# A change to a kernel

A Trainium2 kernel in raw Bass. Each change is traced through the code before it is run; then its result is given, and at the end why.

## The inputs

From the reference program:

~~~python
D_MODEL = 1024
BATCH = 1
SEQ = 512
DEPTH = 2
D_NSA = 512
D_LRU = 512
D_CONV = 512
D_MIX = D_NSA + D_LRU + D_CONV
HEAD_DIM = 64
N_HEADS = D_NSA // HEAD_DIM
N_KV = 2
N_REP = N_HEADS // N_KV
KV_W = N_KV * HEAD_DIM
L_CMP = 32
S_CMP = 16
CMP_HIDDEN = 256
L_SLC = 64
K_SEL = 16
WINDOW = 512
Q_BLOCK = 128
N_BRANCH = 3
ROPE_THETA = 10000.0
LRU_BLOCKS = 8
LRU_BLOCK_W = D_LRU // LRU_BLOCKS
LRU_CONV = 4
LRU_C = 8.0
CONV_K = 31
EPS = 1e-6
NEG = -1e30
FORCE = 1e4
COL_SIZES = (D_NSA, KV_W, KV_W, KV_W, KV_W, KV_W, KV_W, N_HEADS * N_BRANCH,
             D_NSA, D_LRU, D_LRU, D_CONV, D_CONV, D_CONV)
N_IN = D_NSA * 2 + KV_W * 6 + N_HEADS * N_BRANCH + D_LRU * 2 + D_CONV * 3
GRID_W = 64
MEM_LEN = 256
NEG_2 = -1e30
A_HEADS = 8
A_KV_HEADS = 2
B_HEADS = 8
B_KV_HEADS = 2
B_WINDOW = 128
C_HEADS = 8
C_Q_RANK = 256
C_KV_RANK = 128
C_NOPE = 64
C_ROPE = 32
C_V = 64
D_HEADS = 8
D_WIN_R = 8
D_WIN_C = 16
X_HEADS = 4
X_HEAD_DIM = 128
IN_AB = sum(AB_SIZES)
def setup_inputs(seed=0):
    out = dict(first_inputs(seed))
    for name, value in second_inputs(seed + 1).items():
        if name != "x":
            out[name + "_2"] = value
    return out
def setup_inputs(seed=0):
    import zlib
    import numpy as np
    out = dict(_drawn_inputs(seed))
    spreads = {}
    factors = {'norm_g': 3.485,
     'b_gate': 8.0,
     'cmp_pos': 8.0,
     'lru_b_a': 8.0,
     'lru_b_i': 8.0,
     'conv_dw_b': 3.587,
     'conv_ln_g': 6.511,
     'conv_ln_b': 7.163,
     'g_mix_2': 3.475,
     'g_qa_2': 8.0,
     'g_ka_2': 8.0,
     'sink_b_2': 64.0,
     'g_cq_2': 8.0,
     'g_ckv_2': 8.0,
     'rpb_d_2': 6.407,
     'g_xq_2': 7.287,
     'g_mem_2': 4.42}
    for name, (base, spread) in spreads.items():
        noise = np.random.default_rng([zlib.crc32(name.encode()), seed]).standard_normal(out[name].shape)
        drawn = base * np.exp(spread * noise) if base else spread * noise
        out[name] = __import__('jax').numpy.asarray(drawn.astype(out[name].dtype))
    for name, factor in factors.items():
        out[name] = (out[name] * factor).astype(out[name].dtype)
    return out
~~~

## The kernel

This version passes the check below. Parts that the changes do not touch are left out, as marked.

~~~python
from contextlib import ExitStack
import numpy as np
import concourse.bass as bass
from concourse import mybir
F32 = mybir.dt.float32
F32R = mybir.dt.float32r
I32 = mybir.dt.int32
ALU = mybir.AluOpType
ACT = mybir.ActivationFunctionType
AX = mybir.AxisListType
P = 128
T = 512
NT = T // P
D = 1024
DC = D // P
LAYERS = 2
HD = 64
# ... lines 18 to 21 left out
CONV_K = 31
# ... lines 23 to 32 left out
RAW_RING = 7
SPLIT_RING = 4
# ... lines 35 to 49 stand in the diff
HEAD_KINDS = ("q", "z_nsa", "qn", "qr")
class Strip:
    def __init__(self, part, kind, idx, weight, layer, col, chunks, operand, width=P, cols=T, twice=False, stat=None):
        self.part, self.kind, self.idx, self.weight, self.layer = part, kind, idx, weight, layer
        self.col, self.width, self.chunks, self.operand, self.cols = col, width, chunks, operand, cols
# ... lines 55 to 57 left out
        if kind in HEAD_KINDS:
            first = col - P * idx + HD * idx
            self.columns = np.concatenate([np.arange(first, first + HD), np.arange(first + 4 * HD, first + 5 * HD)])
class Piece:
    def __init__(self, at, k, m, w, strip):
        self.at, self.k, self.m, self.w, self.strip = at, k, m, w, strip
        self.whole = strip.whole
        self.pool = not self.whole and not (strip.part[0] in ("XK", "XV") and k)
def plan():
    strips = []
    def add(*a, **k):
# ... lines 69 to 75 stand in the diff
             ("z_nsa", 0), ("z_nsa", 1), ("z_nsa", 2), ("z_nsa", 3)]
        for kind, *i in b:
            if kind == "c":
                add(("B", l), "cmp1", tuple(i), "cmp_w1", (l, i[0]), P * i[1], 16, ("cmp", l, i[0]), cols=2 * N_CMP)
            elif kind == "d":
# ... lines 81 to 86 stand in the diff
            add(("OUT", l), "resid", c, "w_out", l, P * c, 12, ("mix", l), stat=("h1", l + 1) if l + 1 < LAYERS else ("h2", 0))
    for l in range(LAYERS):
# ... lines 89 to 120 left out
        for half in range(2):
# ... lines 122 to 128 left out
    at, pieces = 0, []
    for n, s in enumerate(strips):
        s.n, s.pieces = n, []
# ... lines 132 to 138 left out
def part_range(strips, part):
    ns = [s.n for s in strips if s.part == part]
    return range(ns[0], ns[-1] + 1)
# ... lines 142 to 149 left out
PARAM_AT = {}
# ... lines 151 to 166 left out
def build(nc, stream, x_in, mem_in, pos_in, par_in, const_in, extra_in, lruw_in, bias_in, out, counts):
    STRIPS, PIECES, _ = plan()
    new = {}
    first_pass = counts is None
    with ExitStack() as ctx:
# ... lines 172 to 178 left out
        def mark(topic, key=None, by=1):
            seen = new.setdefault(topic, {})
            seen["#"] = seen.get("#", 0) + by
            assert key is None or key not in seen, (topic, key)
            if key is not None:
                seen[key] = seen["#"]
            return sem(topic), by
        def after(topic, key=None):
            if key is None:
                return sem(topic), new[topic]["#"]
            if first_pass:
                return sem(topic), 1
            return sem(topic), counts[topic][key]
# ... lines 192 to 206 left out
        ybuf = sb("ybuf", [P, 12, T])
# ... lines 208 to 213 left out
        PAD = CONV_K - 1
        CONV_W = 4 * (PAD + T)
# ... lines 216 to 222 stand in the diff
        bank = [ctx.enter_context(nc.psum_tensor(f"bank{i}", [P, T], F32)) for i in range(8)]
        def C(name):
            a, w = CONST_AT[name]
            return consts[:, a:a + w]
        def PR(name, l=0, i=0, w=1):
            a, _ = PARAM_AT[(name, l)]
            return par[:, a + i:a + i + w]
# ... lines 230 to 253 left out
        def tiles(part):
# ... lines 255 to 281 left out
            elif kind in ("A2", "B2", "C2", "D2"):
                half = part[1]
                heads = range(8) if kind in ("A2", "B2") else range(4)
                for j in range(len(heads) // 2):
                    for i in range(NT):
                        for r in range(2):
# ... lines 288 to 312 left out
                            out.append(dict(q=q, k=k, nk=nk, mask=mask, scale=scale, sink=sink, gate=None, pv=pv,
                                            size=2, pos=r, width=HD, y=ybuf[:, yc, qs], chunks=[yc]))
# ... lines 315 to 337 left out
        u_lru, xc, lr, li, la, gb = tmp(0, T + 3), temp[:, T + 8:2 * T + 8], temp[:, 2 * T + 8:3 * T + 8], \
# ... lines 339 to 342 left out
        vraw = [tmp(4), tmp(5)]
        cmpf = temp[:, 6 * T:6 * T + 1024]
        hid = temp[:, 8 * T:8 * T + 124].rearrange("p (c n) -> p c n", c=2)
        vcr = temp[:, 8 * T + 124:8 * T + 186]
        kcr = temp[:, 8 * T + 186:8 * T + 248]
# ... lines 348 to 353 stand in the diff
        upb, actf = tmp(2), tmp(3)
        mstd = tmp(5, MEM)
# ... lines 356 to 371 left out
        UNITS = []
# ... lines 373 to 424 left out
        for i, step in enumerate(PROGRAM):
            if step[0] == "attend":
                FOLLOWS[step[1]] = next(part_range(STRIPS, st[1])[0] for st in PROGRAM[i:] if st[0] == "strips")
        TURNS = [s.n for s in STRIPS if s.kind in ("v_s", "v_w", "v", "vd", "ukv", "xv")]
# ... lines 429 to 451 stand in the diff
                PROGRAM[i] = ("end", ENDS)
                ENDS += 1
        def split_topic(p):
            return "weights_split_pool" if PIECES[p].pool else "weights_split"
        SLOT_OF, BEFORE_IN_SLOT, used = {}, {}, [None] * SPLIT_RING
        for p, q in enumerate(PIECES):
            if not q.whole:
# ... lines 459 to 464 stand in the diff
            return temp[:, (6 * T + MEM * h):(6 * T + MEM * h + MEM)]
        def mixed(name, k):
            return ybuf[:, mixed_chunk(name, k), :]
        def mixed_chunk(name, k):
            if name[0] == "mix":
                return (4, 0, 8)[k // 4] + k % 4
            return (k + 4) % 8 if name == ("mix2", 1) else k
        def extras(part):
            ex = {}
            def at(i, *stage):
                ex.setdefault(i, []).append(stage)
# ... lines 476 to 493 stand in the diff
                for k in range(4):
                    at(4 + k, "split", ("mix2", 0), k)
                for j in range(3):
                    at(8 * (j + 1) + 8, "split", ("mix2", 0), 4 + j)
# ... lines 498 to 542 left out
        def sums(t):
            at = 136 + t["size"] * (t["g"] % (SUMS // t["size"]))
# ... lines 545 to 571 left out
        def _(sp):
            sp.dma_start(par[:, :], par_in).then_inc(*mark("par_in", 0, 16))
            def load(p):
                q = PIECES[p]
                at, m, w = q.at, q.m, q.w
                if p >= RAW_RING:
                    last = p - RAW_RING
# ... lines 579 to 588 left out
            sp.dma_start(ybuf[:, 1, :].bitcast(I32), pos_in.partition_broadcast(P)).then_inc(*mark("pos_in", 0, 16))
            for p in range(STRIPS[2].pieces[0], len(PIECES)):
                load(p)
            for c in range(DC):
                sp.wait_ge(*after("y_out", c))
                sp.dma_start(out[P * c:P * c + P, :], ybuf[:, c, :]).then_inc(*mark("stored", c, 16))
            sp.wait_ge(*after("stored"))
        @block.tensor
        def _(pe):
# ... lines 598 to 601 left out
            def factor_sum(name):
                _, total, nt, at, _, _, _ = sums_of(name)
                if name == ("h1", 0):
                    pe.wait_ge(*after("const_in", 0))
                pe.wait_ge(*after("squares_added", (name, DC - 1)))
# ... lines 607 to 611 left out
            def factor_spread(name):
# ... lines 613 to 617 left out
                if name == ("h2", 0):
                    r = sums_of(("first", 0))[5]
# ... lines 620 to 631 stand in the diff
                    else:
                        pe.wait_ge(*after(split_topic(p), p))
                    for k in range(k0, k0 + m):
                        if k in between:
                            between[k]()
                        if fresh and s.operand[0] == "cmp":
                            pe.wait_ge(*after("cmp_blocks", s.operand[1:]))
                        elif fresh and s.operand[0] == "hid":
                            pe.wait_ge(*after("cmp_silu", (s.operand[1:], k)))
                        elif fresh:
                            pe.wait_ge(*after("operand", (s.operand, k)))
                        cols = slice((k - k0) * w, (k - k0) * w + w)
                        if s.whole:
                            ins = pe.matmul(dst, w_raw[:, p % RAW_RING, cols], whole_operand(s.operand, k), start=(k == 0), stop=(k == s.chunks - 1))
                        else:
                            j = SLOT_OF[p]
                            ins = three(dst, (w_hi[:, j, cols], w_lo[:, j, cols]), operand(s.operand, k), k == 0, k == s.chunks - 1)
                    ins.then_inc(*mark("weights_used", p))
            def side(n):
# ... lines 651 to 655 left out
                if s.n in TURNS:
                    src, _ = turn_src(s)
                    pe.wait_ge(*after("strip_taken", n))
# ... lines 659 to 663 left out
                if s.kind == "cmp2" and s.idx == 1:
                    pe.wait_ge(*after("strip_taken", n))
# ... lines 666 to 722 left out
            def attend(part):
                ts, between = ATT[part], extras(part)
                def scores(pair):
                    for t in pair:
# ... lines 727 to 733 stand in the diff
                            if x == 1:
                                ins.then_inc(*mark("scores", t["a"]))
                def turn(t):
# ... lines 737 to 739 left out
                        pe.wait_ge(*after("probs_copied", a - 2))
                    for b, (_, rows) in enumerate(t["pv"]):
# ... lines 742 to 750 stand in the diff
                                    stop=(branch == branches - 1 and last))
                    if last:
                        ins.then_inc(*mark("values", a))
# ... lines 754 to 761 stand in the diff
                            for t in pair:
                                value(t, b)
# ... lines 764 to 768 left out
                for i in range(len(ts) + OUT_LAG + 1):
                    if i % 2 == 0:
# ... lines 771 to 773 left out
                        if TURN_LAG <= s < len(pairs) + TURN_LAG:
                            for t in pairs[s - TURN_LAG]:
# ... lines 776 to 781 stand in the diff
                if kind in ("ln_sum", "ln_var"):
                    pe.wait_ge(*after("ln_added" if kind == "ln_sum" else "ln_squares", l))
                    for i in range(NT):
                        ins = pe.matmul(bank[0][:, i:i + 1], u_conv[:, 0, PAD + P * i:PAD + P * i + P], C("ones")[:, 0:1], start=True, stop=True)
                    ins.then_inc(*mark(kind, l))
                elif kind in ("ln_spread", "ln_spread_factor"):
                    pe.wait_ge(*after("ln_mean" if kind == "ln_spread" else "ln_factor", l))
                    f = LN_MEAN if kind == "ln_spread" else LN_R
# ... lines 790 to 794 left out
            def pe_end(k):
                pe.drain().then_inc(*mark("part_ended_pe", ("P", k)))
                pe.wait_ge(*after("part_ended_act", ("A", k)))
                pe.wait_ge(*after("part_ended", ("D", k)))
            seen = set()
            for step in PROGRAM:
                kind = step[0]
                if kind == "strips":
                    rng = part_range(STRIPS, step[1])
                    name = FACTOR.get(step[1])
                    for n in rng:
                        between = {}
                        if name is not None and n == rng[0] + 1:
                            between = {0: lambda: factor_sum(name), 3 * STRIPS[n].chunks // 4: lambda: factor_spread(name)}
# ... lines 809 to 820 left out
        def _(act):
            state = {"split": 0}
            def split_to(p_end):
                while state["split"] <= min(p_end, len(PIECES) - 1):
                    p = state["split"]
                    state["split"] += 1
                    if PIECES[p].whole:
                        continue
                    m, w, j = PIECES[p].m, PIECES[p].w, SLOT_OF[p]
                    act.wait_ge(*after(f"weights_in{p % RAW_RING}", p))
                    if BEFORE_IN_SLOT[p] is not None:
                        act.wait_ge(*after("weights_used", BEFORE_IN_SLOT[p]))
                    act.activation(w_hi[:, j, 0:m * w], w_raw[:, p % RAW_RING, 0:m * w], ACT.Copy
                                   ).then_inc(*mark("weights_high", p))
# ... lines 835 to 841 left out
            def norm(name, g, l, last):
                if name in LAST_USE:
                    act.wait_ge(*after("weights_used", last_of(LAST_USE[name])))
                for c in range(DC):
# ... lines 846 to 851 left out
                    else:
                        act.wait_ge(*after("strip_taken", SOURCE[name][c]))
# ... lines 854 to 866 left out
                act.wait_ge(*after("factor_spread", name))
                act.activation(mstd if name[0] == "mem" else rstd[:, :], bank[7][:, 0:P * nt], ACT.Copy).then_inc(*mark("factor_in", name))
# ... lines 869 to 876 stand in the diff
                    act.wait_ge(*after("strip_taken", n))
                    act.activation(gb, gb, ACT.Sigmoid).then_inc(*mark("glu_sig", n))
                elif k == "g":
                    act.wait_ge(*after("strip_taken", n))
                    act.activation(gsb, gsb, ACT.Sigmoid, bias=PR("b_gate", s.layer)[0:24, :]).then_inc(*mark("gates_sig", s.layer))
                elif k in ("qn", "kn", "cq", "ckv"):
                    act.wait_ge(*after("strip_taken", n))
# ... lines 884 to 886 left out
                elif k == "cmp1":
                    kv, c = s.idx
                    act.wait_ge(*after("strip_taken", n))
                    act.activation(hid[:, c, :], hid[:, c, :], ACT.Silu).then_inc(*mark("cmp_silu", (s.layer, c)))
                elif k == "pw2":
                    act.wait_ge(*after("strip_taken", n))
                    high(("mix", s.layer), 8 + s.idx, mixed(("mix", s.layer), 8 + s.idx))
                elif k == "resid" and s.stat is not None:
                    act.wait_ge(*after("strip_taken", n))
                    if s.stat == ("h2", 0):
                        x = x_t[:, s.idx, :]
                        square(("first", 0), s.idx, x)
                        act.wait_ge(*after("squares", (("first", 0), s.idx)))
                        act.activation(x, x, ACT.Copy, scale=PR("final_g", 0, s.idx)).then_inc(*mark("x_gained", s.idx))
# ... lines 901 to 908 left out
                elif k == "cmp2" and s.idx == 0:
                    act.wait_ge(*after("strip_taken", n))
                    act.activation(kc_hi[:, :, 0:N_CMP], kcr.rearrange("p (g n) -> p g n", g=2), ACT.Copy
                                   ).then_inc(*mark("kc_high", s.layer[0]))
                elif k in ("qd", "kd", "xq", "xk"):
                    act.wait_ge(*after("strip_taken", n))
# ... lines 915 to 944 left out
            def roped(n):
                s = STRIPS[n]
                for u in s.units:
                    dst = UNITS[u][1]
                    if isinstance(dst, int):
                        rows = 96 if s.kind == "uq" else P
                        act.wait_ge(*after("roped", u))
                        act.activation(side_hi[0:rows, dst, :], rr[0:rows, :], ACT.Copy).then_inc(*mark("roped_high", u))
# ... lines 953 to 955 left out
            def late(n):
# ... lines 957 to 961 left out
                if s.kind == "u_lru":
                    l, c = s.layer, s.idx
                    act.wait_ge(*after("lru_b2", (l, c)))
                    act.activation(lr, lr, ACT.Sqrt).then_inc(*mark("lru_root", (l, c)))
            def attend(part):
                ts, between = ATT[part], extras(part)
# ... lines 968 to 977 left out
                def copy(t):
                    a = t["a"]
                    act.wait_ge(*after("probs_turned", a))
                    if a >= PT_RING:
                        act.wait_ge(*after("values", a - PT_RING))
# ... lines 983 to 999 stand in the diff
                elif kind == "ln_silu":
                    act.wait_ge(*after("ln_scaled", (l, c)))
                    act.activation(acc[:, c, :], acc[:, c, :], ACT.Silu, scale=PR("ln_g", l, c), bias=PR("ln_b", l, c)
# ... lines 1003 to 1006 left out
            def split(name, k):
                g = Y_GROUP.get((name, mixed_chunk(name, k)))
                if g is not None:
                    act.wait_ge(*after("outputs_taken", g))
                high(name, k, mixed(name, k))
            def load_bias(half):
                act.dma_start(bias_t.rearrange("p h a b -> p (h a b)"), bias_in[half]).then_inc(*mark("bias_in", half, 16))
            def sines():
                act.wait_ge(*after("angles", 0))
                act.activation(sin_t[:, :], ybuf[:, 2, :], ACT.Sin).then_inc(*mark("sines", 0))
                act.activation(cos_t[:, :], ybuf[:, 3, :], ACT.Sin).then_inc(*mark("sines", 1))
            def act_end(k):
                act.drain().then_inc(*mark("part_ended_act", ("A", k)))
# ... lines 1020 to 1080 left out
        def _(dve):
            state = {"split": 0}
            def settle(ins):
                ins.then_inc(*mark("dve_step"))
                dve.wait_ge(*after("dve_step"))
            def split_to(p_end):
                while state["split"] <= min(p_end, len(PIECES) - 1):
                    p = state["split"]
                    state["split"] += 1
                    if PIECES[p].whole or PIECES[p].pool:
                        continue
                    n, j = PIECES[p].m * PIECES[p].w, SLOT_OF[p]
                    dve.wait_ge(*after("weights_high", p))
                    dve.tensor_tensor(w_lo[:, j, 0:n], w_raw[:, p % RAW_RING, 0:n], w_hi[:, j, 0:n].bitcast(F32), ALU.subtract
                                      ).then_inc(*mark("weights_split", p))
# ... lines 1096 to 1121 left out
            def factor(name):
                _, _, nt, at, v, r, t = sums_of(name)
                r1 = sums_of(("first", 0))[5]
                if name == ("h2", 0):
                    factor(("first", 0))
                    dve.wait_ge(*after("factor", ("first", 0)))
# ... lines 1128 to 1132 left out
                else:
                    dve.tensor_scalar(v, bank[7][:, at:at + nt], 1.0 / D, EPS, ALU.mult, ALU.add).then_inc(*mark("mean_square", name))
# ... lines 1135 to 1144 left out
            def scaled(n, dst, rows=P, factor=None):
                s = STRIPS[n]
                f = rstd if factor is None else factor
                return dve.tensor_tensor(dst, bank[n % 2][0:rows, 0:s.cols], f[0:rows, 0:s.cols], ALU.mult)
            def evac(n):
                s = STRIPS[n]
# ... lines 1151 to 1158 stand in the diff
                    scaled(n, u_lru[:, LRU_K - 1:]).then_inc(*mark("strip_taken", n))
                    dve.wait_ge(*after("strip_taken", n))
                    w = lambda j: PR("lru_conv_w", l, 4 * c + j)
                    settle(dve.tensor_scalar(xc, u_lru[:, 0:T], w(0), PR("lru_conv_b", l, c), ALU.mult, ALU.add))
# ... lines 1163 to 1167 left out
                elif k == "glu_b":
                    scaled(n, gb).then_inc(*mark("strip_taken", n))
                elif k == "glu_a":
                    l, c = s.layer, s.idx
                    u = u_conv[:, c, PAD:]
                    scaled(n, u).then_inc(*mark("strip_taken", n))
                    dve.wait_ge(*after("strip_taken", n))
# ... lines 1175 to 1177 left out
                elif k in ("q", "k_s", "k_w", "k_c", "qr", "kr", "krope"):
                    rows = 96 if k == "krope" else P
                    scaled(n, raw[n % 2][0:rows, :], rows).then_inc(*mark("strip_taken", n))
                elif k == "uq":
                    dve.tensor_copy(raw[n % 2][0:96, :], src[0:96, :]).then_inc(*mark("strip_taken", n))
                elif k in ("v_s", "v_w", "v", "vd"):
                    scaled(n, turn_src(s)[0]).then_inc(*mark("strip_taken", n))
                elif k == "v_c":
                    scaled(n, vcb).then_inc(*mark("strip_taken", n))
                elif k == "g":
                    scaled(n, gsb, 24).then_inc(*mark("strip_taken", n))
                elif k in ("qn", "kn", "cq", "ckv"):
                    scaled(n, HN(n)).then_inc(*mark("strip_taken", n))
                elif k == "cmp1":
                    dve.tensor_copy(hid[:, s.idx[1], :], src[:, 0:62]).then_inc(*mark("strip_taken", n))
                elif k == "cmp2":
                    l = s.layer[0]
                    if s.idx == 0:
                        dve.tensor_copy(kcr, src[:, 0:62]).then_inc(*mark("strip_taken", n))
# ... lines 1197 to 1204 left out
                        dve.tensor_copy(vcr, src[:, 0:62]).then_inc(*mark("strip_taken", n))
                elif k == "pw2":
                    c = 8 + s.idx
                    dve.tensor_tensor(ybuf[:, c, :], src[:, :], ybuf[:, c, :], ALU.mult).then_inc(*mark("strip_taken", n))
                elif k == "resid":
                    dve.tensor_tensor(x_t[:, s.idx, :], src[:, :], x_t[:, s.idx, :], ALU.add).then_inc(*mark("strip_taken", n))
# ... lines 1211 to 1220 left out
                    dve.tensor_copy(vraw4[:, i, :], src[:, :]).then_inc(*mark("strip_taken", n))
# ... lines 1222 to 1235 left out
            def head_factor(n):
                w, size, v, r, t = head_sums(n)
# ... lines 1238 to 1305 left out
            def rope(n):
                s = STRIPS[n]
                for u in s.units:
                    dst = UNITS[u][1]
# ... lines 1310 to 1328 left out
            def later(n):
                if STRIPS[n].kind in ("qn", "kn"):
                    rope(n)
                if STRIPS[n].kind == "u_lru":
# ... lines 1333 to 1341 stand in the diff
                    head_norm(n)
                if s.kind == "u_lru":
# ... lines 1344 to 1347 left out
                    dve.scalar_tensor_tensor(out=lr, in0=xc, scalar=1.0, in1=lr, op0=ALU.add, op1=ALU.mult).then_inc(*mark("lru_b2", (l, c)))
            def cmp_blocks(l, kv):
                if kv == 1:
                    dve.wait_ge(*after("weights_used", last_of(cmp_strip(l, 0, 1))))
                pos = PR("cmp_pos", l, 32 * kv, 32).rearrange("p (a k) -> p a k", a=2)
                dst = cmpf[:, 0:992].rearrange("p (k g n) -> p k g n", k=16, g=2)
# ... lines 1354 to 1362 left out
            def attend(part):
                ts, between = ATT[part], extras(part)
# ... lines 1365 to 1392 left out
                        ins = dve.tensor_scalar(e, e, total, None, ALU.mult)
                    ins.then_inc(*mark("probs", a))
# ... lines 1395 to 1401 stand in the diff
                        ins = dve.tensor_copy(t["y"], o if w == HD else o.rearrange("p (r q) -> p r q", r=2))
                    ins.then_inc(*mark("outputs_taken", g))
                for i in range(len(ts) + OUT_LAG + 1):
                    if i == OUT_LAG + 3:
                        split_to(last_of(FOLLOWS[part]))
                    if i < len(ts):
                        maxed(ts[i])
                    if NORM_LAG <= i < len(ts) + NORM_LAG:
# ... lines 1410 to 1424 stand in the diff
                elif kind == "ln_centre":
                    dve.wait_ge(*after("ln_spread", l))
                    dve.tensor_tensor(acc[:, c, :], acc[:, c, :], bank[0][:, :], ALU.subtract).then_inc(*mark("ln_centred", (l, c)))
                elif kind == "ln_factor":
                    dve.wait_ge(*after("ln_var", l))
# ... lines 1430 to 1435 left out
                    dve.tensor_tensor(LN_R, LN_R, LN_T, ALU.mult).then_inc(*mark("ln_factor", l))
                elif kind == "ln_scale":
                    dve.wait_ge(*after("ln_spread_factor", l))
                    dve.tensor_tensor(acc[:, c, :], acc[:, c, :], bank[0][:, :], ALU.mult).then_inc(*mark("ln_scaled", (l, c)))
                elif kind == "ln_split":
                    low(("un", l), c, acc[:, c, :])
            def dve_end(k):
                dve.drain().then_inc(*mark("part_ended", ("D", k)))
# ... lines 1444 to 1469 stand in the diff
                ang, k, r, rc = (ybuf[:, i, :] for i in range(4))
                settle(dve.tensor_copy(ang, k.bitcast(I32)))
# ... lines 1472 to 1483 left out
                half = float(np.float32(np.pi / 2))
# ... lines 1485 to 1554 left out
        def _(pool):
            def settle(ins):
                ins.then_inc(*mark("pool_step"))
                pool.wait_ge(*after("pool_step"))
# ... lines 1559 to 1568 left out
            def layer_norm(l):
                pool.wait_ge(*after("conv_taps", l))
                s = [u_conv[:, c, PAD:] for c in range(4)]
                pool.tensor_tensor(s[0], acc[:, 0, :], acc[:, 1, :], ALU.add).then_inc(*mark("ln_pool"))
                pool.tensor_tensor(s[1], acc[:, 2, :], acc[:, 3, :], ALU.add).then_inc(*mark("ln_pool"))
                pool.wait_ge(*after("ln_pool"))
                pool.tensor_tensor(s[0], s[0], s[1], ALU.add).then_inc(*mark("ln_added", l))
                for c in range(4):
                    pool.wait_ge(*after("ln_centred", (l, c)))
                    pool.tensor_tensor(s[c], acc[:, c, :], acc[:, c, :], ALU.mult).then_inc(*mark("ln_pool"))
                for a, b in ((0, 1), (2, 3), (0, 2)):
# ... lines 1580 to 1586 stand in the diff
                    pool.wait_ge(*after("weights_high", p))
                    pool.tensor_tensor(w_lo[:, j, 0:n], w_raw[:, p % RAW_RING, 0:n], w_hi[:, j, 0:n].bitcast(F32), ALU.subtract
                                       ).then_inc(*mark("weights_split_pool", p))
                if p == last_of(1):
# ... lines 1591 to 1594 left out
def shape_constants():
# ... lines 1596 to 1611 left out
    pos = np.arange(T)
# ... lines 1613 to 1629 left out
def pack_weights(a):
    strips, pieces, size = plan()
# ... lines 1632 to 1636 left out
    for s in strips:
        if isinstance(s.weight, tuple):
            name, half = s.weight
# ... lines 1640 to 1651 left out
def pack_params(a):
# ... lines 1653 to 1655 left out
    def put(name, l, v):
        at, w = PARAM_AT[(name, l)]
        out[:v.shape[0], at:at + w] = v
    for l in range(LAYERS):
# ... lines 1660 to 1664 left out
        pos = a["cmp_pos"][l].reshape(2, 16, 2, HD).transpose(3, 0, 2, 1).reshape(HD, 64)
# ... lines 1666 to 1714 left out
~~~

## The check

Each version is built for the chip and then run in the instruction-level simulator with its race detector on. The run must end, and the outputs must be finite and agree with the reference within bounds. A version can fail by a data race, a semaphore race, a deadlock, NaN or inf, wrong values, a read of memory that it has not written, or a refusal by the build. The simulator fills memory that was never written with NaN and refuses most reads of bytes that still belong to an earlier tile. The race detector takes semaphore waits and drains, with what follows from them, as order. Queue order serves between TensorE's matmuls and transposes, except in the row-tile case below; on another engine it does not order a compute instruction's write after an earlier compute instruction's read, whatever the distance. It also counts as data races, when nothing orders them, two engines on one PSUM bank and 32-partition quadrant, reads included; two matmuls from different row tiles of one tiling mode into one bank and quadrant; and two Pool instructions in which different Q7 cores both read or both write the same 16 partitions, the cores being counted from each operand's start partition. A wait on an engine's compute instruction covers its earlier compute instructions. Most reads of SBUF or PSUM bytes last written under another tensor's name are refused, padding included.

## Change 1, to the kernel above

~~~diff
--- before.py
+++ after.py
@@ -35,15 +35,16 @@
 TURN_LAG = 2
 VALUE_LAG = 3
 OUT_LAG = 7
-LN_TILES = 54
+LN_TILES = 60
 NORM_LAG = 2
 LOW_LAG = 2
 E_RING = 6
 PT_RING = 4
-SCORES = (1, 2, 3)
 SUMS = 24
-TAPS = {"A": [0, 0, 0, 0, 3] + 3 * [6, 1, 6, 1, 3],
-        "B": [5, 0, 5, 1, 5, 1, 1, 0, 4, 1, 5, 1, 5, 1, 5, 2, 5, 5, 6, 6, 6]}
+TAPS = {"A": [0, 0, 1] + 3 * [0, 5, 1],
+        "B": [5, 0, 5, 1, 5, 1, 1, 0, 4, 1, 5, 1, 5, 1, 5, 2, 5, 5, 6, 6, 5],
+        "NSA": [0, 0, 0] + 12 * [1, 1, 1, 0]}
+FILL_STEPS = [3, 5, 6, 8, 9, 11, 12, 14, 15, 17, 18, 20, 21, 23, 24, 26]
 COLS = dict(zip(
     ("q", "k_c", "v_c", "k_s", "v_s", "k_w", "v_w", "g", "z_nsa", "u_lru", "z_lru", "glu_a", "glu_b", "z_conv"),
     np.cumsum([0, 512, 128, 128, 128, 128, 128, 128, 24, 512, 512, 512, 512, 512]).tolist()))
@@ -69,7 +70,7 @@
         strips.append(Strip(*a, **k))
     for l in range(LAYERS):
         for c in range(4):
-            for kind in ("z_lru", "u_lru", "glu_b", "glu_a", "z_conv"):
+            for kind in ("u_lru", "glu_b", "glu_a"):
                 add(("A", l), kind, c, "w_in", l, COLS[kind] + P * c, DC, ("h1", l))
         b = [("k_c", 0), ("v_c", 0), ("q", 0), ("c", 0, 0), ("q", 1), ("c", 0, 1), ("q", 2), ("d", 0), ("q", 3), ("c", 1, 0),
              ("k_s", 0), ("c", 1, 1), ("v_s", 0), ("d", 1), ("k_w", 0), ("g", 0), ("v_w", 0),
@@ -81,6 +82,8 @@
                 add(("B", l), "cmp2", i[0], "cmp_w2", (l, i[0]), 0, 2, ("hid", l, i[0]), width=HD, cols=2 * N_CMP, twice=True)
             else:
                 add(("B", l), kind, i[0], "w_in", l, COLS[kind] + P * i[0], DC, ("h1", l))
+        for kind, c in [(k, c) for half in (0, 2) for k in ("z_lru", "z_conv") for c in (half, half + 1)]:
+            add(("Z", l), kind, c, "w_in", l, COLS[kind] + P * c, DC, ("h1", l))
         for c in range(4):
             add(("PW", l), "pw2", c, "conv_w_pw2", l, P * c, 4, ("un", l))
         for c in range(DC):
@@ -216,7 +219,7 @@
         conv_area = sb("conv_area", [P, CONV_W + 5 * T])
         u_conv = conv_area[:, 0:CONV_W].rearrange("p (c t) -> p c t", c=4)
         acc = conv_area[:, CONV_W:CONV_W + 4 * T].rearrange("p (c t) -> p c t", c=4)
-        TEMP = 11 * T
+        TEMP = 12 * T
         temp = sb("temp", [P, TEMP])
         def tmp(i, n=T):
             return temp[:, i * T:i * T + n]
@@ -348,6 +351,7 @@
         gsb = temp[0:24, 9 * T:10 * T]
         hs, hm, vcb = [tmp(6), tmp(7)], tmp(5), tmp(9)
         krb = tmp(10)
+        zl = [tmp(10), tmp(11)]
         E = [tmp(i) for i in range(E_RING)]
         PT = [tmp(E_RING + i) for i in range(PT_RING)]
         gbuf = [tmp(0), tmp(1)]
@@ -429,23 +433,33 @@
         for i, n in enumerate(TURNS):
             STRIPS[n].turn = i
         ATT, Y_GROUP, at_tile, at_group = {}, {}, 0, 0
-        held = {}
+        held, emptied = {}, {}
         for step in PROGRAM:
             if step[0] == "attend":
                 ts = tiles(step[1])
                 family = {"NSA": ("mix", step[1][1]), "X2": ("mix3", step[1][1]), "A2": ("mix2", 0), "B2": ("mix2", 0)}.get(step[1][0], ("mix2", 1))
                 for t in ts:
                     t["a"], t["g"] = at_tile, at_group
-                    banks = SCORES if step[1][0] == "NSA" and at_tile - ts[0]["a"] < LN_TILES else SCORES + (0,)
+                    t["first"], t["last"] = t["pos"] == 0, t["pos"] == t["size"] - 1
+                    nsa = step[1][0] == "NSA"
+                    banks = (1, 2, 3, 0) if not nsa else (2, 3, 7) if at_tile - ts[0]["a"] < LN_TILES else (2, 3, 7, 1)
+                    t["out"] = 6 if nsa or at_group % 2 == 0 else 7
+                    t["emptied"] = emptied.get(t["out"])
+                    if t["last"]:
+                        emptied[t["out"]] = at_group
                     t["bank"] = banks[(at_tile - ts[0]["a"]) % len(banks)]
                     t["held"] = held.get(t["bank"])
                     held[t["bank"]] = at_tile
-                    t["first"], t["last"] = t["pos"] == 0, t["pos"] == t["size"] - 1
                     at_tile += 1
                     at_group += t["last"]
                     for c in t["chunks"]:
                         Y_GROUP[family, c] = t["g"]
                 ATT[step[1]] = ts
+        FILL, FILL_AT = {}, {}
+        for l in range(LAYERS):
+            FILL["NSA", l] = part_range(STRIPS, ("Z", l))
+            ps = [p for n in FILL["NSA", l] for p in STRIPS[n].pieces]
+            FILL_AT["NSA", l] = {2 * s: p for s, p in zip(FILL_STEPS, ps)}
         ENDS = 0
         for i, step in enumerate(PROGRAM):
             if step[0] == "end":
@@ -459,6 +473,9 @@
                 SLOT_OF[p] = len(SLOT_OF) % SPLIT_RING
                 BEFORE_IN_SLOT[p] = used[SLOT_OF[p]]
                 used[SLOT_OF[p]] = p
+        def fill_done(part, i):
+            p = FILL_AT.get(part, {}).get(i - 2)
+            return None if p is None or PIECES[p].strip.pieces[-1] != p else PIECES[p].strip.n
         def last_of(n):
             return STRIPS[min(n, len(STRIPS) - 1)].pieces[-1]
         def XV(h):
@@ -476,18 +493,20 @@
             kind = part[0]
             if kind == "NSA":
                 l = part[1]
-                at(8, "ln_sum", l)
-                at(10, "ln_mean", l)
-                at(12, "ln_spread", l)
+                at(26, "z_silu", l, 0)
+                at(56, "z_silu", l, 1)
+                at(55, "ln_sum", l)
+                at(57, "ln_mean", l)
+                at(59, "ln_spread", l)
+                at(75, "ln_var", l)
+                at(77, "ln_factor", l)
+                at(80, "ln_spread_factor", l)
                 for c in range(4):
-                    at(14 + c, "ln_centre", l, c)
-                    at(44 + c, "ln_scale", l, c)
+                    at(61 + c, "ln_centre", l, c)
+                    at(82 + c, "ln_scale", l, c)
                     at(96 + c // 2, "ln_silu", l, c)
                     at(98 + c // 2, "ln_split", l, c)
                     at(66 + c, "split", ("mix", l), c)
-                at(35, "ln_var", l)
-                at(37, "ln_factor", l)
-                at(41, "ln_spread_factor", l)
                 for j in range(3):
                     at(24 * (j + 1) + 10, "split", ("mix", l), 4 + j)
             elif kind == "B2":
@@ -620,12 +639,12 @@
                     for i in range(nt):
                         ins = pe.matmul(bank[5][:, P * i:P * i + P], r[:, i:i + 1].to_broadcast([P, P]), ident, start=True, stop=True)
                     ins.then_inc(*mark("first_spread", 0))
-            def strip(n, fresh, between):
+            def strip(n, fresh, between, only=None):
                 s = STRIPS[n]
-                if n >= 2:
+                if n >= 2 and only in (None, s.pieces[0]):
                     pe.wait_ge(*after("strip_taken", n - 2))
                 dst = bank[n % 2][0:s.out, 0:s.cols]
-                for p in s.pieces:
+                for p in s.pieces if only is None else (only,):
                     k0, m, w = PIECES[p].k, PIECES[p].m, PIECES[p].w
                     if s.whole:
                         pe.wait_ge(*after(f"weights_in{p % RAW_RING}", p))
@@ -727,7 +746,7 @@
                         if t["held"] is not None:
                             pe.wait_ge(*after("maxed", t["held"]))
                         if part[0] == "NSA" and t["a"] == ts[LN_TILES]["a"]:
-                            pe.wait_ge(*after("ln_scaled", (part[1], 3)))
+                            pe.wait_ge(*after("strip_taken", FILL[part][-1]))
                     for x, y in ((0, 0), (0, 1), (1, 0)):
                         for t in pair:
                             ins = pe.matmul(score_bank(t), t["q"][x], t["k"][y], start=(x + y == 0), stop=(x == 1))
@@ -742,9 +761,9 @@
                         ins = pe.transpose(bank[4 + a % 2][0:rows, P * b:P * b + P], E[a % E_RING][:, P * b:P * b + rows], ident)
                     ins.then_inc(*mark("probs_turned", a))
                 def value(t, b):
-                    a, g, w, r = t["a"], t["g"], t["width"], t["pos"] % 2
+                    a, w, r = t["a"], t["width"], t["pos"] % 2
                     v, rows = t["pv"][b]
-                    dst = bank[6 + g % 2][HD * r:HD * r + HD, 0:P] if w == HD else bank[6 + g % 2][:, P * r:P * r + P]
+                    dst = bank[t["out"]][HD * r:HD * r + HD, 0:P] if w == HD else bank[t["out"]][:, P * r:P * r + P]
                     branches, branch = t["size"] // 2, t["pos"] // 2
                     last = b == len(t["pv"]) - 1
                     ins = pe.matmul(dst, v, PT[a % PT_RING][0:rows, P * b:P * b + P], start=(branch == 0 and b == 0),
@@ -754,8 +773,8 @@
                 def values(pair):
                     for t in pair:
                         pe.wait_ge(*after("probs_copied", t["a"]))
-                        if t["first"] and t["g"] >= 2:
-                            pe.wait_ge(*after("outputs_taken", t["g"] - 2))
+                        if t["first"] and t["emptied"] is not None:
+                            pe.wait_ge(*after("outputs_taken", t["emptied"]))
                     blocks = range(len(pair[0]["pv"]))
                     if pair[0]["width"] == HD:
                         for b in blocks:
@@ -776,6 +795,9 @@
                                 turn(t)
                         if VALUE_LAG <= s < len(pairs) + VALUE_LAG:
                             values(pairs[s - VALUE_LAG])
+                    if i in FILL_AT.get(part, ()):
+                        p = FILL_AT[part][i]
+                        strip(PIECES[p].strip.n, False, {}, p)
                     for stage in between.get(i, ()):
                         extra_stage(*stage)
             def extra_stage(kind, l, c=None):
@@ -869,8 +891,12 @@
             def evac(n):
                 s = STRIPS[n]
                 k = s.kind
-                if k in ("z_lru", "z_conv", "z_nsa"):
-                    c = s.idx + {"z_nsa": 0, "z_lru": 4, "z_conv": 8}[k]
+                if k == "z_lru":
+                    z = zl[s.idx % 2]
+                    act.wait_ge(*after("strip_taken", n))
+                    act.activation(z, z, ACT.Silu).then_inc(*mark("z_silu", n))
+                elif k in ("z_conv", "z_nsa"):
+                    c = s.idx + {"z_nsa": 0, "z_conv": 8}[k]
                     act.wait_ge(*after("strip_taken", n))
                     act.activation(ybuf[:, c, :], ybuf[:, c, :], ACT.Silu).then_inc(*mark("z_silu", n))
                 elif k == "glu_b":
@@ -983,17 +1009,28 @@
                     rows, n = t["pv"][0][1], P * len(t["pv"])
                     act.activation(PT[a % PT_RING][0:rows, 0:n], bank[4 + a % 2][0:rows, 0:n], ACT.Copy).then_inc(*mark("probs_copied", a))
                 for i in range(len(ts) + OUT_LAG + 1):
-                    if i == OUT_LAG + 3:
+                    if i == (max(FILL_AT[part]) + 4 if part in FILL_AT else OUT_LAG + 3):
                         split_to(last_of(FOLLOWS[part]))
+                    if part in FILL_AT and i == 0:
+                        split_to(STRIPS[FILL[part][0]].pieces[-1])
                     if 2 * TURN_LAG <= i < len(ts) + 2 * TURN_LAG:
                         copy(ts[i - 2 * TURN_LAG])
                     if i < len(ts):
                         exps(ts[i])
+                    if i in FILL_AT.get(part, ()):
+                        split_to(min(FILL_AT[part][i] + 2, last_of(FILL[part][-1])))
                     for stage in between.get(i, ()):
                         extra_stage(*stage)
             def extra_stage(kind, l, c=None):
                 if kind == "split":
+                    if l[0] == "mix" and c == 0:
+                        act.wait_ge(*after("weights_used", last_of(FILL["NSA", l[1]][-1])))
+                    if l[0] == "mix" and c < 4:
+                        act.wait_ge(*after("z_mixed", (l[1], c)))
                     split(l, c)
+                elif kind == "z_silu":
+                    for n in FILL["NSA", l][4 * c:4 * c + 4]:
+                        evac(n)
                 elif kind == "ln_factor":
                     act.wait_ge(*after("ln_mean_square", l))
                     act.activation(LN_R, LN_V, ACT.Sqrt).then_inc(*mark("ln_root", l))
@@ -1151,8 +1188,10 @@
                 k = s.kind
                 dve.wait_ge(*after("weights_used", last_of(n)))
                 src = bank[n % 2]
-                if k in ("z_lru", "z_conv", "z_nsa"):
-                    c = s.idx + {"z_nsa": 0, "z_lru": 4, "z_conv": 8}[k]
+                if k == "z_lru":
+                    scaled(n, zl[s.idx % 2]).then_inc(*mark("strip_taken", n))
+                elif k in ("z_conv", "z_nsa"):
+                    c = s.idx + {"z_nsa": 0, "z_conv": 8}[k]
                     scaled(n, ybuf[:, c, :]).then_inc(*mark("strip_taken", n))
                 elif k == "u_lru":
                     l, c = s.layer, s.idx
@@ -1333,9 +1372,7 @@
                     l, c = STRIPS[n].layer, STRIPS[n].idx
                     dve.wait_ge(*after("lru_root", (l, c)))
                     settle(dve.tensor_tensor(lr, lr, li, ALU.mult))
-                    settle(dve.tensor_tensor_scan(xc, la, lr, 0.0, ALU.mult, ALU.add))
-                    dve.wait_ge(*after("z_silu", n - 1))
-                    settle(dve.tensor_tensor(ybuf[:, 4 + c, :], xc, ybuf[:, 4 + c, :], ALU.mult))
+                    settle(dve.tensor_tensor_scan(ybuf[:, 4 + c, :], la, lr, 0.0, ALU.mult, ALU.add))
             def late(n):
                 s = STRIPS[n]
                 if ends_norm(s):
@@ -1395,7 +1432,7 @@
                 def output(t):
                     g, w = t["g"], t["width"]
                     dve.wait_ge(*after("values", t["a"]))
-                    o = bank[6 + g % 2][:, 0:P if w == HD else 2 * P]
+                    o = bank[t["out"]][:, 0:P if w == HD else 2 * P]
                     if t["gate"] is not None:
                         ins = dve.tensor_tensor(t["y"], o, t["y"], ALU.mult)
                     else:
@@ -1410,15 +1447,24 @@
                         normed(ts[i - NORM_LAG])
                     if OUT_LAG <= i < len(ts) + OUT_LAG and ts[i - OUT_LAG]["last"]:
                         output(ts[i - OUT_LAG])
+                    if fill_done(part, i) is not None:
+                        evac(fill_done(part, i))
                     for stage in between.get(i - LOW_LAG, ()):
-                        if stage[0] in ("split", "ln_split"):
+                        if stage[0] in ("split", "ln_split", "z_silu"):
                             extra_stage(*stage)
                     for stage in between.get(i, ()):
-                        if stage[0] not in ("split", "ln_split"):
+                        if stage[0] not in ("split", "ln_split", "z_silu"):
                             extra_stage(*stage)
+                    taps(part, i)
             def extra_stage(kind, l, c=None):
                 if kind == "split":
                     low(l, c, mixed(l, c))
+                elif kind == "z_silu":
+                    for n in FILL["NSA", l][4 * c:4 * c + 2]:
+                        y = ybuf[:, 4 + STRIPS[n].idx, :]
+                        dve.wait_ge(*after("z_silu", n))
+                        dve.tensor_tensor(y, y, zl[STRIPS[n].idx % 2], ALU.mult).then_inc(*mark("z_mixed", (l, STRIPS[n].idx)))
+                        dve.wait_ge(*after("z_mixed", (l, STRIPS[n].idx)))
                 elif kind == "ln_mean":
                     dve.wait_ge(*after("ln_sum", l))
                     dve.tensor_scalar(LN_MEAN, bank[0][:, 0:NT], 1.0 / 512, None, ALU.mult).then_inc(*mark("ln_mean", l))
@@ -1444,26 +1490,28 @@
                 dve.wait_ge(*after("part_ended_pe", ("P", k)))
                 dve.wait_ge(*after("part_ended_act", ("A", k)))
             def taps(part, i):
-                if part[0] in TAPS:
-                    before = 0 if part[0] == "A" else sum(TAPS["A"])
-                    a = before + sum(TAPS[part[0]][:i])
-                    b = a + TAPS[part[0]][i]
-                else:
+                if part[0] not in TAPS or i >= len(TAPS[part[0]]):
                     return
                 l = part[1]
-                for t in range(a, b):
+                kinds = list(TAPS)
+                a = sum(sum(TAPS[k]) for k in kinds[:kinds.index(part[0])]) + sum(TAPS[part[0]][:i])
+                banked = sum(TAPS["A"]) + sum(TAPS["B"]) - 1
+                def home(t):
+                    c, j = t // CONV_K, t % CONV_K
+                    return bank[2][:, :] if t < banked and j < CONV_K - 1 else acc[:, c, :]
+                for t in range(a, a + TAPS[part[0]][i]):
                     c, j = t // CONV_K, t % CONV_K
                     w = PR("dw_w", l, CONV_K * c + j)
-                    run = bank[2][:, :]
+                    if j == 0:
+                        ins = dve.tensor_scalar(home(t), u_conv[:, c, 0:T], w, PR("dw_b", l, c), ALU.mult, ALU.add)
+                    else:
+                        ins = dve.scalar_tensor_tensor(out=home(t), in0=u_conv[:, c, j:j + T], scalar=w, in1=home(t - 1),
+                                                       op0=ALU.mult, op1=ALU.add)
                     if t == 4 * CONV_K - 1:
-                        dve.scalar_tensor_tensor(out=acc[:, c, :], in0=u_conv[:, c, j:j + T], scalar=w, in1=run,
-                                                 op0=ALU.mult, op1=ALU.add).then_inc(*mark("conv_taps", l))
+                        ins.then_inc(*mark("conv_taps", l))
                         dve.wait_ge(*after("conv_taps", l))
-                    elif j == 0:
-                        settle(dve.tensor_scalar(run, u_conv[:, c, 0:T], w, PR("dw_b", l, c), ALU.mult, ALU.add))
                     else:
-                        settle(dve.scalar_tensor_tensor(out=acc[:, c, :] if j == CONV_K - 1 else run, in0=u_conv[:, c, j:j + T], scalar=w,
-                                                        in1=run, op0=ALU.mult, op1=ALU.add))
+                        settle(ins)
             def tables():
                 dve.wait_ge(*after("const_in", 0))
                 dve.wait_ge(*after("pos_in", 0))
@@ -1580,7 +1628,7 @@
                     pool.wait_ge(*after("ln_pool"))
                     ins = pool.tensor_tensor(s[a], s[a], s[b], ALU.add)
                     ins.then_inc(*(mark("ln_pool") if a + b != 2 else mark("ln_squares", l)))
-            ends = {part_range(STRIPS, ("B", l))[-1]: l for l in range(LAYERS)}
+            ends = {part_range(STRIPS, ("Z", l))[-1]: l for l in range(LAYERS)}
             for p, q in enumerate(PIECES):
                 if q.pool:
                     n, j = q.m * q.w, SLOT_OF[p]
~~~

### Trace

1. The diff, hunk by hunk.
- Constants: `LN_TILES` becomes 60, `SCORES` goes, and `TAPS` gains "NSA". `FILL_STEPS` has 16 entries.
- `plan()`: z_lru and z_conv leave part A and form part ("Z", l).
- `TEMP` becomes 12*T, and `zl` names tmp(10) and tmp(11).
- Tile planning: NSA scores use banks 2, 3, 7 and then also 1. NSA outputs use bank 6. `emptied` is new, as are `FILL`, `FILL_AT` and `fill_done`.
- `extras`: z_silu is at 26 and 56, and the layer-norm stages move to 55 and later.
- PE: `strip(..., only)`, the bank 1 gate on strip_taken, values into `t["out"]`, and fill pieces inside attend.
- ACT: evac of z_lru into `zl`, `split_to` calls in attend, and the z_silu stage.
- DVE: z_lru goes to `zl`, the scan goes straight to ybuf, and fill evacs, z_silu products and taps run inside attend.
- Pool: layer_norm is keyed to the end of part Z.

2. Tap counts. A is 1 + 3*6 = 19 over 12 strips. B sums to 69 over 21 strips. NSA is 12*3 = 36. The total is 124 = 4*31. `banked` is 87, so tap 86 (c=2, j=24) is the last in bank 2. Tap 87, the last of B, reads bank 2 and writes acc. Taps 88 to 123 stay in acc, so attention does not share bank 2 with any NSA tap. The final tap falls at i = 49 (3 + 4*11 + 2), and ln_sum is at 55. This part is consistent.

3. Strip numbers for layer 0: A is 0..11, B is 12..32, Z is 33..40, PW starts at 41. The Z order is z_lru 0, z_lru 1, z_conv 0, z_conv 1, then the same for 2 and 3. The fourth Z strip is 36.

4. Pieces per Z strip. The lines that cut pieces are left out. `FILL_AT` zips 16 steps with the pieces of 8 strips, which fits two pieces per strip of 8 chunks. `only in (None, s.pieces[0])` and `pieces[-1] != p` also handle several pieces per strip. With two pieces, the steps 3,5 | 6,8 | 9,11 | 12,14 | ... put the final pieces at i = 10, 16, 22, 28, 34, 40, 46, 52. `fill_done(part, i)` looks at i-2, so DVE takes the strips at i = 12, 18, 24, 30, 36, 42, 48, 54.

5. Does each z_silu stage come after its strips? Stage 1 is at 56 and its last strip is taken at 54, which is fine. Stage 0 is at 26 and runs `for n in FILL["NSA", l][4 * c:4 * c + 4]: evac(n)`, so it covers 33..36. ACT's evac waits on `after("strip_taken", n)`. Strip 36 is issued by PE at i = 28 and taken by DVE at i = 30. ACT stands at i = 26 until then. Lag alone is no fault if PE and DVE can get to 28 and 30 without ACT.

6. Can PE get there? At i = 28, s is 14 (the loop works on pairs at even i; the line setting s is left out). With `VALUE_LAG` 3 it calls `values(pairs[11])`, tiles 22 and 23, before the `if i in FILL_AT` block. `values` begins with `pe.wait_ge(*after("probs_copied", t["a"]))`. ACT does `copy(ts[i - 2 * TURN_LAG])`, so tile 23 is copied at ACT i = 27. ACT is held in the extra stage of i = 26. PE therefore never issues strip 36's last piece, whose `weights_used` DVE's evac requires.

7. The cycle, written out: ACT i=26 waits for strip_taken 36. DVE's evac of 36 waits for weights_used of its last piece. PE reaches that piece only after probs_copied 23. ACT posts that at i = 27, behind the first wait. DVE is likely stopped as well: at i = 29 it runs normed on tile 27, whose exponentials ACT issues at i = 27. The waits use exact counts (`counts[topic][key]`), and strip_taken is raised once per strip by DVE, so could another strip's increment satisfy the wait? Later strips are taken later still, so no increment fills the gap.

8. Would another piece count save it? With one piece per strip, strip 36 would be issued at i = 16 and taken at 18. However, strip 37 would then overwrite `zl[0]` at i = 20, before the silu at 26 and the product at 28, so the stage would be wrong in another way. With three or more, zip would drop pieces, and strips would never finish. Two is the only count that suits 36 to 54 against `zl` reuse.

9. Remaining places. Writes to `zl[0]` for strip 37 at DVE i = 36 follow the stage 0 product at DVE i = 28, which ends in a wait on z_mixed. Split ("mix", c) for c < 4 waits z_mixed on ACT. The extra temp slot is 2 KiB per partition; the full sum cannot be formed from the printed lines. Bank 1 joins the scores at tile 60 after strip_taken of strip 40, taken at i = 54, so PE gets it. Bank 7's first NSA score has no held tile, and its earlier readers sit partly in left-out lines. Bank 6 reuse waits on outputs_taken through `emptied`.

10. Weighing. The cycle between ACT i=26 and PE i=28 does not depend on timing: every wait in it is a program-order fact of queues that block on their waits. It comes in layer 0, before any output is compared. The Trainium skill names unsatisfiable semaphore waits as a usual cause of kernel hangs. The forecast is a deadlock in the first NSA part; its one unseen support is the two-piece split of each Z strip.

Verdict before the run: it deadlocks (chance of passing: 4 in 100).

### Result

The version deadlocked.

~~~text
DeadlockException: Deadlock detected!
simulate(): machine quiescent with 23 timeline(s) still parked — deadlock:
  core 0 I-15618: parked on SemWait { wait: SyncWait { sync_type: semaphore, id: 179, ant_name: Some("s_strip_taken"), wait_mode: sem_ge_imm, wait_value: Some(37), wait_reg: None }, receive_overhead_ns: 8 }
  core 0 I-20808: parked on SemWait { wait: SyncWait { sync_type: semaphore, id: 158, ant_name: Some("s_exps"), wait_mode: sem_ge_imm, wait_value: Some(28), wait_reg: None }, receive_overhead_ns: 7 }
  core 0 I-233: parked on SemWait { wait: SyncWait { sync_type: semaphore, id: 209, ant_name: Some("s_weights_split_pool"), wait_mode: sem_ge_imm, wait_value: Some(64), wait_reg: None }, receive_overhead_ns: 0 }
  core 0 I-26227: parked on SemWait { wait: SyncWait { sync_type: semaphore, id: 139, ant_name: Some("s_weights_high"), wait_mode: sem_ge_imm, wait_value: Some(64), wait_reg: None }, receive_overhead_ns: 35 }
[cut]
~~~

## Trying a fix

Steps 6 and 7 found it: ACT's wait strip_taken 37 is strip 36, DVE's exps 28 is tile 27; both 64s concern a later Z piece. PE's line is cut. The stage must fall from i = 30 to 33. By reading, `ln_sum` also lacks order after strip 40.

~~~diff
--- before.py
+++ after.py
@@ -494,5 +494,5 @@
             if kind == "NSA":
                 l = part[1]
-                at(26, "z_silu", l, 0)
+                at(32, "z_silu", l, 0)
                 at(56, "z_silu", l, 1)
                 at(55, "ln_sum", l)
@@ -803,4 +803,5 @@
             def extra_stage(kind, l, c=None):
                 if kind in ("ln_sum", "ln_var"):
+                    pe.wait_ge(*after("strip_taken", FILL["NSA", l][-1]))
                     pe.wait_ge(*after("ln_added" if kind == "ln_sum" else "ln_squares", l))
                     for i in range(NT):
~~~

At 32, ACT has served PE's step 28 and DVE's step 30. The product at 34 precedes the `zl[0]` write at 36. The added wait orders DVE's read of bank 0 at 54 before `ln_sum` writes it at 55, without a cycle. The remaining risk is the split of mix chunk 4 at 34: if its unseen operand slot holds h1, later Z strips read wrong data. A pass is likelier than not. Chance of passing: 77 in 100.

The patched version passed the check.

The run confirms a cure in the simulator, not on a chip, with the moved work kept. "The stage must fall from i = 30 to 33" sets its lower end too high: ACT's i = 28 has issued the exponentials of tile 28, so 28 or 29 likely serves as well, if PE's left-out loop lines issue scores first. The `ln_sum` wait was not tested alone, and `ln_var`, which needs none, repeats it. Placing both 64s rested on left-out piece lines.

## Why change 1 failed

The rule comes from the code: each queue blocks on its waits, so a stage may wait only for work that its producers can reach without the waiting queue's later iterations. The skill pages list unsatisfiable waits as a cause of hangs, so a chip would hang too. Before the change, the z_lru and z_conv strips ran in part A, outside the attention loop, so no ACT stage in that loop waited for them.

The trace in hindsight. Steps 5 to 7 decided it, and their iteration numbers hold. The result settles step 7's "DVE is likely stopped as well". The two-piece split in step 4 and the pair index in step 6 rested on left-out lines and fit the message, though step 10 counts only the first as unseen. Step 6 also passes over the turn of tile 25, which waits for the same copy of tile 23 before `values` does.

One omission: step 9 did not ask what orders `ln_sum`'s write of bank 0 after DVE reads strip 40 there. Pool's `ln_added` waits for `conv_taps`, last reached on DVE at i = 49, and by `ends` it stands behind Pool's weight splits for part Z; neither follows DVE's read of strip 40. The patched version adds the missing wait; no run showed the race by itself.

To carry over. When work is moved into a software-pipelined loop over several in-order queues, compare the iteration at which a stage waits with the iterations at which its producers run, including what those producers need from the waiting engine's later iterations. Also check that a bank lent to the moved work has been read before its next writer.
